# A change to a kernel

A Trainium2 kernel in raw Bass. Each change is traced through the code before it is run; then its result is given, and at the end why.

## The inputs

From the reference program:

~~~python
D_MODEL = 1024
BATCH = 1
SEQ = 256
DEPTH = 2
CHUNK = 64
N_MIXERS = 2
N_CONV_LAYERS = (DEPTH + 1) // 2
N_MLA_LAYERS = DEPTH // 2
D_FF = 2816
FFN_RES_WEIGHT = 0.5
CONV_WIDTH = 31
N_HEADS = 8
QK_NOPE = 128
QK_ROPE = 64
V_HEAD = 128
Q_LORA = 512
KV_LORA = 256
ROPE_THETA = 10000.0
Q_BLOCK = 128
RMS_EPS = 1e-6
POS_OFFSET_MAX = 65536
DEPTH_2 = 1
GRID_W = 64
CTX_LEN = 256
HG_HEADS = 4
HG_DK = 128
HG_DV = 128
HG_KEY = HG_HEADS * HG_DK
HG_VAL = HG_HEADS * HG_DV
HG_CHUNK = 64
ATT_HEADS = 8
ATT_KV_HEADS = 2
ATT_HEAD_DIM = 64
ATT_GROUPS = ATT_HEADS // ATT_KV_HEADS
ATT_Q = ATT_HEADS * ATT_HEAD_DIM
ATT_KV = ATT_KV_HEADS * ATT_HEAD_DIM
ROPE_AXIS_DIM = ATT_HEAD_DIM // 2
N_EXPERTS = 16
EC_CAPACITY_FACTOR = 2
EXPERT_FF = 1024
IN_SPLITS = (HG_KEY, HG_KEY, HG_KEY, HG_VAL, HG_VAL, ATT_Q, ATT_KV, ATT_KV, D_MODEL, D_MODEL)
IN_COLS = 3 * HG_KEY + 2 * HG_VAL + ATT_Q + 2 * ATT_KV + 2 * D_MODEL
N_MOD = 6
NORM_EPS = 1e-6
_drawn_inputs = setup_inputs
def setup_inputs(seed=0):
    out = dict(first_inputs(seed))
    for name, value in second_inputs(seed + 1).items():
        if name != "x":
            out[name + "_2"] = value
    return out
def setup_inputs(seed=0):
    import zlib
    import numpy as np
    out = dict(_drawn_inputs(seed))
    spreads = {}
    factors = {'ffn_norm1': 4.048,
     'mix_norm': 3.57,
     'ffn_norm2': 4.658,
     'conv_norm': 3.602,
     'mla_q_norm': 8.0,
     'mla_kv_norm': 8.0,
     'ctx_2': 4.542,
     'b_mod_2': 3.941,
     'norm2_g_2': 3.02,
     'hg_norm_g_2': 4.694,
     'q_norm_g_2': 8.0,
     'k_norm_g_2': 8.0}
    for name, (base, spread) in spreads.items():
        noise = np.random.default_rng([zlib.crc32(name.encode()), seed]).standard_normal(out[name].shape)
        drawn = base * np.exp(spread * noise) if base else spread * noise
        out[name] = __import__('jax').numpy.asarray(drawn.astype(out[name].dtype))
    for name, factor in factors.items():
        out[name] = (out[name] * factor).astype(out[name].dtype)
    return out
~~~

## The kernel

This version passes the check below. Parts that the changes do not touch are left out, as marked.

~~~python
from contextlib import ExitStack
import numpy as np
import concourse.bass as bass
from concourse import mybir
F32 = mybir.dt.float32
F32R = mybir.dt.float32r
I32 = mybir.dt.int32
U8 = mybir.dt.uint8
BF16 = mybir.dt.bfloat16
ALU = mybir.AluOpType
ACT = mybir.ActivationFunctionType
AX_X = mybir.AxisListType.X
P = 128
D = 1024
KD = D // P
T = 256
# ... lines 17 to 19 left out
SLOTS = 6
SLOT = 2048
# ... lines 22 to 24 left out
MLA_HEADS, NOPE, ROPE, VH = 8, 128, 64, 128
# ... lines 26 to 49 left out
PLACE = [n % SLOTS if n < FOUR_FROM else (n - FOUR_FROM) % 4 for n in range(FIRST["experts"])]
# ... lines 51 to 55 left out
HALF_ROOM = SLOT + 32
# ... lines 57 to 91 left out
ROWS_FIRST = 32
ROWS_A = {"ffn_norm1": 0, "mix_norm": 16, "ffn_norm2": 32, "conv_norm": 48, "mla_q_norm": 56, "mla_kv_norm": 60,
          "final_norm": 62}
N_ROWS_A = 70
ROWS_B = {"c_2": 0, "c_ctx_2": 8, "b_mod_2": 16, "norm1_g_2": 64, "norm2_g_2": 72, "hg_lb_logits_2": 80,
          "hg_norm_g_2": 96, "final_norm_g_2": 100}
N_ROWS_B = 108
CONST = {}
def constant_table():
    p = np.arange(P)
    parts = {
        "ident": np.eye(P),
        "ones": np.ones((P, T)),
        "headsum": (p[:, None] // ATT_HD == p[None, :] // ATT_HD),
    }
    quad = p[:, None] % 32 == np.arange(32)[None, :]
    def rotation(half):
        m = np.zeros((P, P))
        for col in range(P):
            if col % (2 * half) < half:
                m[col + half, col] = -1.0
            else:
                m[col - half, col] = 1.0
        return m
    parts["rope_rot"] = rotation(ROPE // 2)
    parts["axial_rot"] = rotation(ATT_HD // 4)
    rows = np.repeat(np.arange(T // 64, dtype=np.float32), 64)
    cols = np.tile(np.arange(64, dtype=np.float32), T // 64)
    axis_dim = ATT_HD // 2
    freq = (np.float64(10000.0) ** (-np.arange(0, axis_dim, 2) / axis_dim)).astype(np.float32)
    d = p % ATT_HD
    ang = np.where((d // axis_dim == 0)[:, None], rows[None, :], cols[None, :]).astype(np.float32)
    ang = (ang * freq[d % (axis_dim // 2)][:, None]).astype(np.float32)
    parts["axial_cos"] = np.cos(ang.astype(np.float64))
    parts["axial_sin"] = np.sin(ang.astype(np.float64))
    parts["iota"] = np.tile(np.arange(1, CAP + 1), (P, 1))
    parts["group_sum"] = (p[:, None] % 32 == np.arange(EXPERTS)[None, :])
    parts["cond_sel"] = (p[:, None] % 32 == np.arange(2)[None, :])
    parts["mask_rows"] = (p[:, None] == 0) & (p[None, :] < CHUNK)
    parts["mask_cols"] = np.tile(np.where(p < CHUNK, 0.0, MASKED), (P, 1))
    parts["quad"] = quad
    parts["inv_freq"] = (np.float64(10000.0) ** (-2.0 * (p % (ROPE // 2)) / ROPE))[:, None]
    at = 0
    for name, a in parts.items():
        CONST[name] = (at, at + a.shape[1])
        at += a.shape[1]
    return np.concatenate([np.asarray(a, np.float64).astype(np.float32) for a in parts.values()], axis=1)
def level_masks():
    s, t = np.arange(P)[:, None], np.arange(P)[None, :]
    m = [(s // (2 * h) == t // (2 * h)) & (s // h != t // h) for h in LEVELS] + [s == t]
    return np.ascontiguousarray(np.stack(m, axis=1).astype(np.int32))
CONSTANTS = constant_table()
MASKS = level_masks()
TWO_PI = 2.0 * np.pi
PI_A = 6.28125
PI_B = float(np.float32(np.round((TWO_PI - PI_A) * 2.0 ** 20) / 2.0 ** 20))
PI_C = float(np.float32(TWO_PI - PI_A - PI_B))
ROUND_MAGIC = 1.5 * 2.0 ** 23
PI_LIMIT = 3.1415925
def build(nc, x, positions, ffn_norm1, ffn1_w1, ffn1_w3, ffn1_w2, mix_norm, ffn_norm2, ffn2_w1, ffn2_w3, ffn2_w2,
          conv_w_pw1, conv_w_dw, conv_norm, conv_w_pw2, mla_w_a, mla_q_norm, mla_kv_norm, mla_w_uq, mla_w_ukv,
          mla_w_o, final_norm, c_2, ctx_2, c_ctx_2, w_mod_2, b_mod_2, norm1_g_2, norm2_g_2, w_in_2,
          hg_lb_logits_2, hg_norm_g_2, q_norm_g_2, k_norm_g_2, w_branch_a_2, w_branch_b_2, w_out_2, w_router_2,
          w_exp_gate_2, w_exp_up_2, w_exp_down_2, final_norm_g_2, constants, masks, out):
    vectors_a = {"ffn_norm1": ffn_norm1, "mix_norm": mix_norm, "ffn_norm2": ffn_norm2, "conv_norm": conv_norm,
                 "mla_q_norm": mla_q_norm, "mla_kv_norm": mla_kv_norm, "final_norm": final_norm}
    vectors_b = {"c_2": c_2, "c_ctx_2": c_ctx_2, "b_mod_2": b_mod_2, "norm1_g_2": norm1_g_2, "norm2_g_2": norm2_g_2,
                 "hg_lb_logits_2": hg_lb_logits_2, "hg_norm_g_2": hg_norm_g_2, "final_norm_g_2": final_norm_g_2}
    def as_rows(a):
        names = " ".join("abc"[:len(a.shape)])
        flat = a if len(a.shape) == 1 else a.rearrange(f"{names} -> ({names})")
        return flat.rearrange("(r f) -> r f", f=P)
    with ExitStack() as ctx:
        def sb(name, shape, dt=F32):
            return ctx.enter_context(nc.sbuf_tensor(name, shape, dt))
        sems = {}
        def sem(name):
            if name not in sems:
                sems[name] = ctx.enter_context(nc.semaphore(name))
            return sems[name]
# ... lines 172 to 182 stand in the diff
        roots = sb("roots", [P, 4 * T])
        std, rstd = roots[:, 0:2 * T], roots[:, 2 * T:4 * T]
        consts = sb("consts", [P, CONSTANTS.shape[1]])
        mask = sb("mask", [P, len(LEVELS) + 1, P], U8)
        vec_a = sb("vec_a", [P, N_ROWS_A])
        vec_b = sb("vec_b", [P, N_ROWS_B])
        qk_gain = sb("qk_gain", [P, 2])
        w_dw_room = sb("w_dw_room", [P, KD * 32])
        w_dw = w_dw_room[:, 0:2 * CONV_W].rearrange("p (k w) -> p k w", w=CONV_W)
        w_tap = w_dw_room[:, 64:256].rearrange("p (k g m) -> p k g m", g=4, m=8)
        cond_late = w_dw_room[:, :].rearrange("p (k c) -> p k c", c=32)
# ... lines 194 to 199 stand in the diff
        hidden = gated[:, 1, :].rearrange("p (a b t) -> p a b t", a=2, b=2)
        small = sb("small", [P, 64])
        router = sb("router", [P, KD, EXPERTS])
        pos_i = sb("pos_i", [P, T], I32)
        router_g = pos_i[:, :].bitcast(F32).rearrange("p (k e) -> p k e", e=32)
        neg_max, exp_sum, exp_rinv = small[:, 8:10], small[:, 10:12], small[:, 12:14]
        h_root, h_rinv = small[:, 24:26], small[:, 26:28]
        row_gain, eps_sq = small[:, 0:KD], small[:, 30:31]
        router_shift = small[:, 32:32 + EXPERTS]
        pair_gain = small[:, 48:64].rearrange("p (a k) -> p a k", a=2)
        route = std[:, 0:T]
        zero_w = sb("zero_w", [P, 512], BF16)
        eps_col = sb("eps_col", [P, 1])
        lb_tmp = sb("lb_tmp", [P, 3, 2, HG_HEADS])
# ... lines 214 to 220 stand in the diff
        SPLIT_ROOM = (HALF_BUFS - 1) * HALF_ROOM + SLOT
        LOW = ROWS_AT - HALF_BUFS * SLOT - 112
        HID_AT = ROWS_AT + 2 * KD * T
        def split_tensor(name, shape, first):
            return nc.alloc_sbuf_tensor_at(name, shape, F32R, offset=arena_at + 4 * first)
        w_split = split_tensor("w_split", [P, SPLIT_ROOM], LOW)
        x_split = split_tensor("x_split", [P, 2, KD, T], ROWS_AT)
        hid_split = split_tensor("hid_split", [P, 2, 2, 2, T], HID_AT)
        assert LOW + SPLIT_ROOM <= ROWS_AT and HID_AT + 8 * T <= ARENA
        def const(name, rows=P):
            a, b = CONST[name]
            return consts[0:rows, a:b]
        ident, ones = const("ident"), const("ones")
        class Region:
            def __init__(self):
                self.at = 0
            def take(self, *shape, rows=P):
                n = int(np.prod(shape))
                view = arena[0:rows, self.at:self.at + n]
                self.at += n
                assert self.at <= ARENA, self.at
                names = [f"d{i}" for i in range(len(shape))]
                if len(shape) > 1:
                    sizes = dict(zip(names, shape))
                    view = view.rearrange(f"p ({' '.join(names)}) -> p {' '.join(names)}", **sizes)
                return view
        r0 = Region()
        rows_a, rows_b, rows_dw = r0.take(P, rows=N_ROWS_A), r0.take(P, rows=N_ROWS_B), r0.take(D, rows=CONV_W)
        mask_in = r0.take(len(LEVELS) + 1, P).bitcast(I32)
        r1 = Region()
        PAD = CONV_W - 1
        WIDE = T + CONV_W - 3
        conv_in, glu_sig = r1.take(6, PAD + T + 1), r1.take(2, 2 * T)
        shifted_1, shifted_2 = r1.take(2, 4, WIDE), r1.take(2, 4, WIDE)
        cond_pad = r1.take(KD, 32)
        mod_rows = gated[:, 0, :].rearrange("p (r c) -> p r c", r=2)
        conv_acc = xn[:, :, T:2 * T]
        CONV_PLACE = (0, 1, 2, 1)
        def conv_pair(p):
            return conv_in[:, 2 * CONV_PLACE[p]:2 * CONV_PLACE[p] + 2, :]
        kept = nc.dram_tensor("kept", [3, 32, 2, 4, PAD + T + 1], F32).ap()
        x_room = arena[:, ROWS_AT:ROWS_AT + 2 * KD * T]
        shifted_3 = x_room[:, 0:8 * WIDE].rearrange("p (k g t) -> p k g t", k=2, g=4)
        shifted = {1: shifted_1, 2: shifted_2, 3: shifted_3}
        def tap_room(j):
            if j in (2, 3):
                room = arena[:, ARENA - 2048 + 1024 * (j - 2):ARENA - 2048 + 1024 * (j - 1)]
            elif j in (4, 5):
                return squares[:, 4 * (j - 4):4 * (j - 4) + 4, T:2 * T]
            else:
                room = x_room[:, 8 * WIDE:8 * WIDE + 1024] if j == 6 else gated[:, 1, :]
            return room.rearrange("p (g n) -> p g n", g=4)
# ... lines 273 to 279 stand in the diff
        rope_a, rope_b, v_tok = r2.take(5, T), r2.take(5, T), r2.take(TT, MLA_HEADS, VH)
        mla_p, mla_pt = r2.take(3, 384), r2.take(2, 3, P)
        rope_k = r2.take(2, T)
        cos_t, sin_t, ang, turns, pos_f = (r2.take(T) for _ in range(5))
# ... lines 284 to 293 stand in the diff
            if (name, j) == ("mla_o", 1):
                return tail_r[:, :, :]
            if (name, j) in (("mla_a", 0), ("mla_a", 2), ("ukv", 1), ("mla_o", 2)):
                return squares_r[:, :, T:2 * T]
            return gated_r[:, 0:4, :] if (name, j) == ("mla_a", 3) else gated_r[:, :, :]
        def mla_place(name, j, tile):
            place = tile[:, PLACE[FIRST[name] + j], :]
            if name == "uq":
                return place[:, 0:1536].rearrange("p (k a c) -> p k a c", k=4, a=2)[:, :, :, 0:P]
            if (name, j) == ("mla_a", 3):
                if tile is ring_r:
                    return place[:, 512:1536].rearrange("p (k a c) -> p k a c", k=KD, a=2)
                return place[:, 0:512].rearrange("p (k c) -> p k c", c=ROPE).unsqueeze(2).to_broadcast([P, KD, 2, ROPE])
            return place.rearrange("p (k c) -> p k c", c=256)
        def mla_part(view, name, j, o):
            if name == "uq" or (name, j) == ("mla_a", 3):
                return view
            return view[:, 4 * o:4 * o + 4, :] if name == "ukv" else view[:, :, o * P:o * P + P]
        def mla_hi(name, j, o):
            hi = mla_room(name, j)
            if (name, j) == ("mla_a", 3):
                return hi.rearrange("p b (d a c) -> p (b d) a c", a=2, c=ROPE)
            return mla_part(hi.rearrange("p k (a c) -> p k a c", a=2) if name == "uq" else hi, name, j, o)
        r3 = Region()
        hg_q = r3.take(HG_HEADS, T)
        key_f, key_b = r3.take(HG_HEADS, 2 * T), r3.take(HG_HEADS, 2 * T)
        log_f, log_b = r3.take(HG_HEADS, 2 * T), r3.take(HG_HEADS, 2 * T)
        hg_v = r3.take(4, 512)
        att_q, att_k = r3.take(4, T), r3.take(ATT_KV, 2 * T)
        att_v = r3.take(4, P)
# ... lines 324 to 330 stand in the diff
        w_roots = nc.alloc_sbuf_tensor_at("w_roots", [P, KD, P], F32R, offset=roots_at)
        def w_hi(s):
            if s in (14, 16, 18, 20):
                return x_hi[:, :, 0:T]
            own = 0 if s < 12 and s % 2 == 1 or s == 13 else 1
            return w_gates[:, own, :].rearrange("p (k c) -> p k c", k=KD)
        def w_hi_half(s, o):
            if s == 19:
                return w_roots[:, :, :] if o == 0 else w_gates[:, 1, 1024:2048].rearrange("p (k c) -> p k c", k=KD)
            return w_hi(s)[:, :, o * P:o * P + P]
        def w_lo_half(s, o):
            return w_rest[:, PLACE[w_in_slot(s)], :, o * P:o * P + P]
        def w_in_half(s, o):
            return slot(w_in_slot(s)).rearrange("p (k c) -> p k c", k=KD)[:, :, o * P:o * P + P]
        HI_BEFORE = {14: 12, 15: 12, 16: 14, 17: 15, 18: 16, 19: 17, 20: 18}
        hg_gate = gated[:, 0, :].rearrange("p (a t) -> p a t", t=T)
        state0 = gated[:, 1, :].rearrange("p (d h v) -> p d h v", d=2, h=HG_HEADS)
        decay = squares[:, :, :].rearrange("p k t -> p (k t)").rearrange("p (r d h t) -> p r d h t", r=2, d=2, h=HG_HEADS)
        q_lvl = log_f.rearrange("p a t -> p (a t)").rearrange("p (r h t) -> p r h t", r=2, h=HG_HEADS)
        k_lvl = log_b.rearrange("p a t -> p (a t)").rearrange("p (r h t) -> p r h t", r=2, h=HG_HEADS)
        hg_p = tok[:, :, :].rearrange("p s (h t) -> p s h t", h=HG_HEADS)
        key_dec = xn[:, :, 0:T].rearrange("p (d h) t -> p d h t", d=2)
        key_dec_t = decay[:, 1].rearrange("p d h t -> p (d h t)").rearrange("p (d s c) -> p d s c", d=2, s=TT)
        q_dec = decay[:, 0]
        o_sq = decay[:, 1, 0]
        o_hg = decay[:, 1, 1]
        att_rot = q_lvl.rearrange("p r h t -> p (r h t)")
        att_sq = k_lvl.rearrange("p r h t -> p (r h t)")
        att_qr = key_f.rearrange("p a t -> p (a t)")[:, 0:4 * T].rearrange("p (a t) -> p a t", t=T)
        att_kr = key_f.rearrange("p a t -> p (a t)")[:, 4 * T:8 * T].rearrange("p (a t) -> p a t", t=2 * T)
        att_p = key_b.rearrange("p a t -> p (a t)")[:, 0:2048].rearrange("p (r h k) -> p r h k", r=2, h=2)
        att_pt = att_rot[:, 0:2048].rearrange("p (r h k q) -> p r h k q", r=2, h=2, k=4)
        mod_rows_end = key_b.rearrange("p a t -> p (a t)")[:, 0:1024].rearrange("p (r c) -> p r c", r=2)
        att_rinv = pre_c.rearrange("p d h t -> p (d h t)")[:, 0:2048]
        o_att = hg_q
        merged = xn[:, :, 0:T]
        h_sq = tok[:, :, :].rearrange("p s (a t) -> p (s a) t", t=T).rearrange("p (b a) t -> p b a t", a=2)
        def laid(view, *shape):
            names = [f"d{i}" for i in range(len(shape))]
            return view.rearrange(f"p ({' '.join(names)}) -> p {' '.join(names)}", **dict(zip(names, shape)))
        GROUP = 4
        x_exp = laid(arena[:, 0:KD * GROUP * CAP], KD, GROUP * CAP)
        gate_rows = arena[:, 17408:17920]
        aff, slot_tok = (laid(arena[:, a:a + TT * EXPERTS], TT, EXPERTS) for a in (22016, 22048))
        top8 = arena[:, 22080:22088]
        aff_e = laid(att_stat[:, 0:2, :].rearrange("p a b -> p (a b)"), TT, EXPERTS)
        choice = laid(roots[:, :], 4, T)
        gate_e, hid_e = choice[:, 0, :], choice[:, 1, :]
        y_e = choice[:, 2:4, :].rearrange("p a t -> p (a t)")
        work_a, work_b, chosen, slot_t = (choice[:, i, :] for i in range(4))
        spent = consts[:, CONST["headsum"][0]:CONST["axial_sin"][1]]
        picks = laid(spent[:, 0:TT * GROUP * CAP], TT, GROUP * CAP)
        spread_cur = spent[:, 256:512]
        hid_t = laid(spent[:, 512:768], KD, CAP)
        pick_cur = laid(spent[:, 768:832], TT, CAP)
        squares_flat = squares[:, :, :].rearrange("p k t -> p (k t)")
        xn_flat = xn[:, :, :].rearrange("p k t -> p (k t)")
        N_EXPERTS = FIRST["experts"]
        ring_flat = ring[:, :, :].rearrange("p s c -> p (s c)")
        pairs = [arena[:, a:a + 2 * SLOT] for a in (9216, 17920, 5120, 1024)] + [squares_flat] + \
                [ring_flat[:, a * SLOT:(a + 2) * SLOT] for a in (2, 4)] + [arena[:, 13312:13312 + 2 * SLOT]] + \
                [ring_flat[:, 0:2 * SLOT], xn_flat]
        apart = [gated[:, :, :].rearrange("p a c -> p (a c)"), h[:, :, :].rearrange("p k t -> p (k t)")]
        tiles = [pair[:, half * SLOT:half * SLOT + SLOT] for pair in pairs for half in range(2)] + apart
        TILES, LAST_TILE = len(tiles), 12 * EXPERTS - 1
        EARLY_TILES = TILES + 6
        GAIN_TILE = 12 * (EXPERTS - 1)
        gain_row = tiles[GAIN_TILE % TILES][:, 0:D]
        slot_full = [sem(f"slot_full_{i}") for i in range(SLOTS)]
        slot_free = sem("slot_free")
        half_done = sem("half_done")
        def wait_free(sp, n, more=0):
            if PRIOR[n] is not None:
                sp.wait_ge(slot_free, PRIOR[n] + 1 + more)
        def wait_full(pe, n, more=0):
            pe.wait_ge(slot_full[PLACE[n]], 16 * LOADS[n] + more)
        def wait_done(eng, n, more=0):
            if n in HALF:
                eng.wait_ge(half_done, HALF[n] + 2 + more)
            else:
                eng.wait_ge(slot_free, n + 1 + more)
        x_banks = banks(0, 4).rearrange("p (k t) -> p k t", t=T)
        def slot(n):
            return ring[:, PLACE[n], :]
# ... lines 415 to 445 left out
        def _(sp):
# ... lines 447 to 478 left out
            def ffn(f):
# ... lines 480 to 502 left out
                for c in range(first):
                    n = n0 + 2 + 3 * c
                    up(n, w1, c + 1, 0)
                    if n == SLOTS - 1:
# ... lines 507 to 574 left out
            def tile_load(i):
                src = exp_tiles[i % 12 // 2][i // 12][:, i % 2 * SLOT:i % 2 * SLOT + SLOT]
# ... lines 577 to 627 left out
        def _(pe):
# ... lines 629 to 642 left out
                pe.wait_ge(sem("x_split_ready"), X_BEFORE[name] + (pieces or X_PIECES[name]))
# ... lines 644 to 663 left out
                        pe.wait_ge(sem("squares_ready"), SQ_BEFORE[m] + i // per + 1)
# ... lines 665 to 763 left out
                    pe.wait_ge(sem("root_applied"), j // 2 - 1)
# ... lines 765 to 802 left out
            pe.wait_ge(sem("root_applied"), KD // 2)
# ... lines 804 to 814 left out
            pe.wait_ge(sem("squares_ready"), SQ_BEFORE["context"] + 1)
# ... lines 816 to 838 left out
            for j in range(3):
                hi, lo = mla_room("mla_a", j), mla_place("mla_a", j, ring_r)
                for o in range(2):
                    wait_part("mla_a", j, o)
                    c = slice(o * P, o * P + P)
                    for k in range(KD):
                        if j == 0 and o == 0 and k % 2 == 0:
                            wait_x("mla", k // 2 + 1)
                        for w, part in ((hi, 0), (hi, 1), (lo, 0)):
                            last = mm(ps[:, j, o * T:o * T + T], w[:, k, c], mla_x[:, part, k, :],
# ... lines 849 to 859 left out
            for k in range(KD):
                for w, part in ((hi, 0), (hi, 1), (lo, 0)):
                    last = mm(ps[:, 3, 0:T], w[:, k].rearrange("p a c -> p (a c)"), mla_x[:, part, k, :],
# ... lines 863 to 869 left out
            for j in range(4):
# ... lines 871 to 876 left out
                for o in range(2):
                    for k in range(4):
                        w = hi[:, k, o * P:o * P + P]
                        for i, (w, x) in enumerate(((w, lat_hi), (w, lat_lo), (lo[:, k, o, :], lat_hi))):
                            mm(ps[:, b, o * T:o * T + T], w, x[:, k, :], start=(k == 0 and i == 0), stop=(k == 3 and i == 2))
                for k in range(4):
                    for o in range(2):
                        c = k * 384 + 192 * o + NOPE
                        last = mm(ps[64 * o:64 * o + 64, b + 1, 0:T], slot(n)[:, c:c + ROPE], latent_n[:, k, :],
# ... lines 886 to 891 left out
            for j in range(2):
# ... lines 893 to 899 left out
                for o in range(4):
                    for k in range(2):
                        for i, (w, x) in enumerate(((hi, lat_hi), (hi, lat_lo), (lo, lat_hi))):
# ... lines 903 to 906 left out
                for t in range(TT):
                    for k in range(2):
                        for i, (w, x) in enumerate(((hi, lat_hi), (hi, lat_lo), (lo, lat_hi))):
# ... lines 910 to 914 left out
                    pe.wait_ge(sem("root_applied"), KD // 2 + 3)
# ... lines 916 to 947 left out
            def mla_product(j, o, first, end):
                wait_part("mla_o", j, o)
                hi, lo = mla_room("mla_o", j), mla_place("mla_o", j, ring_r)
                for k in range(first, end):
                    for i, (w, x) in enumerate(((hi, o_hi), (hi, o_lo), (lo, o_hi))):
                        last = mm(ps[:, j, o * T:o * T + T], w[:, k, o * P:o * P + P], x[:, k, :],
                                  start=(k == 0 and i == 0), stop=(k == MLA_HEADS - 1 and i == 2))
                return last
            for i in range(MLA_HEADS + 3):
                if i < MLA_HEADS:
# ... lines 958 to 962 left out
                if 2 <= i < MLA_HEADS + 2:
                    mla_turn(i - 2)
                if i == MLA_HEADS + 1:
                    pe.wait_ge(sem("mla_exp"), 2 * (MLA_HEADS - 1))
# ... lines 967 to 970 left out
            pe.wait_ge(sem("mla_out_taken"), MLA_HEADS)
            for j in range(4):
                for o in range(2):
                    last = mla_product(j, o, BEGUN if j == 0 and o == 0 else 0, MLA_HEADS)
# ... lines 975 to 994 left out
            def project(step):
# ... lines 996 to 1013 left out
                if name == "i":
                    wait_rest(s, 1)
                    lo = w_rest[:, PLACE[n], :, :]
                    for t in range(4):
                        for k in range(KD):
                            tokens = slice(t * P, t * P + P)
                            for part, (x_, w_) in enumerate(((x_hi, w_hi(s)), (x_hi, lo), (x_rest, w_hi(s)))):
# ... lines 1021 to 1027 left out
                for o in {"ak": (0,), "av": (1,)}.get(name, (0, 1)):
# ... lines 1029 to 1031 left out
                    for k in range(KD):
# ... lines 1033 to 1035 left out
                        mm(out_, hi, x_hi[:, k, rows], start=(k == 0), stop=False)
                        mm(out_, hi, x_rest[:, k, rows], start=False, stop=False)
                        last = mm(out_, lo, x_hi[:, k, rows], start=False, stop=(k == KD - 1))
# ... lines 1039 to 1211 left out
                pe.wait_ge(sem("squares_ready"), SQ_ALL + 4 + a)
# ... lines 1213 to 1268 left out
            def take(i):
                pe.wait_ge(tile_full(i), tile_count(i))
                return tiles[i % TILES]
            def expert(e):
                group, own = e // GROUP, slice((e % GROUP) * CAP, (e % GROUP) * CAP + CAP)
                final = e == EXPERTS - 1
                def product(m, j, src):
                    w = take(12 * e + 4 * m + j)
# ... lines 1277 to 1334 left out
        def _(act):
# ... lines 1336 to 1339 left out
                fn(squares[:, first:first + k_tiles, 0:n], src, ACT.Square).then_inc(sem("squares_ready"), 1)
# ... lines 1341 to 1365 left out
            def start_products(n0, gain, updates, norm, bank):
# ... lines 1367 to 1372 left out
                for k in range(KD):
# ... lines 1374 to 1383 left out
                    if k % 2 == 1:
                        ins.then_inc(sem("x_hi"), 1)
# ... lines 1386 to 1473 left out
            fn(squares[:, :, T:2 * T], ctx_rows, ACT.Square).then_inc(sem("squares_ready"), 1)
# ... lines 1475 to 1482 left out
            for g in range(4):
# ... lines 1484 to 1486 left out
                fn(x_g, x_g, ACT.Silu).then_inc(sem("x_hi"), 1)
# ... lines 1488 to 1498 left out
            def mla_weights(name, j, parts=(0, 1)):
# ... lines 1500 to 1504 left out
                for o in parts:
                    if o < MLA_PARTS[name, j]:
                        fn(mla_hi(name, j, o), mla_part(mla_place(name, j, ring), name, j, o), ACT.Copy
# ... lines 1508 to 1510 left out
            for k in range(KD):
                if k % 2 == 0:
                    act.wait_ge(sem("h_updated"), 4 * 3 + k // 2 + 1)
                ins = fn(mla_x[:, 0, k, :], h[:, k, :], ACT.Copy, scale=gains("mix_norm", 1)[:, k:k + 1])
                if k % 2 == 1:
                    ins.then_inc(sem("x_hi"), 1)
# ... lines 1517 to 1521 left out
            act.wait_ge(sem("root_applied"), KD // 2 + 1)
            square(latent[:, 0:4, :], 0, T)
# ... lines 1524 to 1527 left out
            fn(lat_hi[:, 0:4, :], latent_n[:, 0:4, :], ACT.Copy).then_inc(sem("x_hi"), 1)
            act.wait_ge(sem("root_applied"), KD // 2 + 2)
            square(latent[:, 4:6, :], 4, T)
# ... lines 1531 to 1533 left out
            fn(lat_hi[:, 4:6, :], latent_n[:, 4:6, :], ACT.Copy).then_inc(sem("x_hi"), 1)
# ... lines 1535 to 1574 left out
            for i in range(MLA_HEADS + 2):
                if i < MLA_HEADS:
# ... lines 1577 to 1584 left out
            act.wait_ge(sem("mla_out"), MLA_HEADS)
# ... lines 1586 to 1598 left out
            for g in range(4):
                act.wait_ge(sem("modulated"), SHIFTED["tokens"] + g + 1)
                fn(x_hi[:, 2 * g:2 * g + 2, T:2 * T], x_in[:, 2 * g:2 * g + 2, :], ACT.Copy).then_inc(sem("x_rounded"), 1)
            for g in range(2):
                fn(x_hi[:, 4 * g:4 * g + 4, 0:T], xn[:, 4 * g:4 * g + 4, 0:T], ACT.Copy).then_inc(sem("x_rounded"), 1)
# ... lines 1604 to 1720 left out
                fn(h_sq[:, piece, :, :], h[:, 2 * piece:2 * piece + 2, :], ACT.Square).then_inc(sem("squares_ready"), 1)
            for a in range(2):
                act.wait_ge(sem("h_updated"), 4 * 7 + a)
                fn(h_sq[:, 3, a, :], h[:, KD - 2 + a, :], ACT.Square).then_inc(sem("squares_ready"), 1)
# ... lines 1725 to 1778 left out
        def _(dve):
# ... lines 1780 to 1808 left out
            def x_lo(name):
                for g in range(4):
                    dve.wait_ge(sem("x_hi"), X_BEFORE[name] + g + 1)
                    hi, lo = (x_split[:, part, 2 * g:2 * g + 2, :] for part in range(2))
                    dve.tensor_tensor(lo, x_in[:, 2 * g:2 * g + 2, :], hi.bitcast(F32), ALU.subtract
                                      ).then_inc(sem("x_split_ready"), 1)
# ... lines 1815 to 1826 left out
            def update(factor, after, slots=None, f=None, los_last=False, rows=x_split):
                def lo(piece):
                    dve.wait_ge(sem("x_hi"), X_BEFORE[after[0]] + piece + 1)
# ... lines 1830 to 1832 left out
                    ins.then_inc(sem("x_split_ready"), 1)
# ... lines 1834 to 1849 left out
            def mla_weights(name, j, parts=(0, 1)):
                for o in parts[:MLA_PARTS[name, j]]:
                    dve.wait_ge(sem("w_hi_ready"), MLA_BEFORE[name, j] + o + 1)
                    dve.tensor_tensor(mla_part(mla_place(name, j, ring_r), name, j, o),
                                      mla_part(mla_place(name, j, ring), name, j, o), mla_hi(name, j, o).bitcast(F32),
# ... lines 1855 to 1859 left out
                dve.wait_ge(sem("squares_ready"), SQ_BEFORE[f"ffn{f}"] + 1)
# ... lines 1861 to 1908 left out
            for piece in range(4):
                if piece == 2:
                    split_lo(FIRST["ffn0"], 0)
                dve.wait_ge(sem("x_hi"), X_BEFORE["ffn0"] + piece + 1)
# ... lines 1913 to 1915 left out
                ins.then_inc(sem("x_split_ready"), 1)
# ... lines 1917 to 1947 left out
                                  ).then_inc(sem("root_applied"), 1)
            def glu(pair):
                dve.wait_ge(sem("root_applied"), pair + 1)
# ... lines 1951 to 2052 left out
            ffn(2, after_slot=FIRST["mla_a"], after=("mla", gains("mix_norm", 1)), rows=mla_x)
# ... lines 2054 to 2057 left out
            dve.wait_ge(sem("squares_ready"), SQ_BEFORE["mla"] + 1)
# ... lines 2059 to 2069 left out
                                  ).then_inc(sem("root_applied"), 1)
            def latent_rest(name, first, end):
                dve.wait_ge(sem("x_hi"), X_BEFORE[name] + 1)
                dve.tensor_tensor(lat_lo[:, first:end, :], latent_n[:, first:end, :], lat_hi[:, first:end, :].bitcast(F32),
                                  ALU.subtract).then_inc(sem("x_split_ready"), 1)
            r = ROWS_A["mla_q_norm"]
            scaled_rows(latent[:, 0:4, :], latent_ps[:, 0:4, :], 4, FIRST["mla_a"] + 1)
            mla_weights("mla_a", 3)
            mla_weights("uq", 0)
            dve.wait_ge(sem("root_applied"), KD // 2 + 1)
            normed("mla_q", latent_n[:, 0:4, :], latent[:, 0:4, :], vec_a[:, r:r + 4], region=T)
            scaled_rows(latent[:, 4:6, :], latent_ps[:, 4:6, :], 2, FIRST["mla_a"] + 2)
# ... lines 2082 to 2084 left out
            dve.wait_ge(sem("root_applied"), KD // 2 + 3)
            normed("mla_kv", latent_n[:, 4:6, :], latent[:, 4:6, :], vec_a[:, r + 4:r + 6])
# ... lines 2087 to 2141 left out
            def mla_take(hd):
                dve.wait_ge(sem("mla_out"), hd + 1)
                step(dve.tensor_copy(o_hi[:, hd, :], ps[:, 5 + hd % 2, 0:T]))
                settle()
                dve.tensor_tensor(o_lo[:, hd, :], ps[:, 5 + hd % 2, 0:T], o_hi[:, hd, :].bitcast(F32), ALU.subtract
                                  ).then_inc(sem("mla_out_taken"), 1)
            for i in range(MLA_HEADS + 3):
                if i < MLA_HEADS:
# ... lines 2150 to 2152 left out
                if 1 <= i <= MLA_HEADS:
# ... lines 2154 to 2172 left out
            def rest_x(piece, k, rows):
                dve.wait_ge(sem("x_rounded"), piece)
                dve.tensor_tensor(x_rest[:, k, rows], xn[:, k, rows], x_hi[:, k, rows].bitcast(F32), ALU.subtract
# ... lines 2176 to 2373 left out
                    dve.wait_ge(sem("squares_ready"), SQ_ALL + 2)
                    step(dve.tensor_tensor(h_sq[:, 0, :, :], h_sq[:, 0, :, :], h_sq[:, 1, :, :], ALU.add))
                    settle()
                    dve.wait_ge(sem("squares_ready"), SQ_ALL + 3)
# ... lines 2378 to 2467 left out
~~~

## The check

Each version is built for the chip and then run in the instruction-level simulator with its race detector on. The run must end, and the outputs must be finite and agree with the reference within bounds. A version can fail by a data race, a semaphore race, a deadlock, NaN or inf, wrong values, a read of memory that it has not written, or a refusal by the build. The simulator fills memory that was never written with NaN and refuses most reads of bytes that still belong to an earlier tile.

## Change 1, to the kernel above

~~~diff
--- before.py
+++ after.py
@@ -172,11 +172,18 @@
         ps = ctx.enter_context(nc.psum_tensor("banks", [P, 8, 512], F32))
         def banks(first, n):
             return ps[:, first:first + n, :].rearrange("p b c -> p (b c)")
+        def start_at(phase):
+            gap = (phase - -(-nc.sbuf_base // 32) * 32) % 128
+            if gap:
+                sb(f"gap_{nc.sbuf_base}", [P, gap // 4])
+        start_at(0)
         ring_at = -(-nc.sbuf_base // 32) * 32
-        ring = sb("ring", [P, SLOTS, SLOT])
+        ring_room = sb("ring", [P, SLOTS * SLOT + 16])
+        ring = ring_room[:, 0:SLOTS * SLOT].rearrange("p (s c) -> p s c", s=SLOTS)
         h = sb("h", [P, KD, T])
         xn_at = -(-nc.sbuf_base // 32) * 32
         xn = sb("xn", [P, KD, 2 * T])
+        start_at(0)
         squares_at = -(-nc.sbuf_base // 32) * 32
         squares = sb("squares", [P, KD, 2 * T])
         roots_at = -(-nc.sbuf_base // 32) * 32
@@ -194,6 +201,7 @@
         mod = sb("mod", [P, N_MOD * KD, 2])
         gain_mod = sb("gain_mod", [P, 4, KD])
         tok = sb("tok", [P, TT, D])
+        start_at(0)
         gated_at = -(-nc.sbuf_base // 32) * 32
         gated = sb("gated", [P, 2, 2 * 512])
         silu_gate = gated[:, 0, :].rearrange("p (a c) -> p a c", a=2)
@@ -214,7 +222,8 @@
         floor = sb("floor", [P, 2, 2, HG_HEADS])
         mla_stat = sb("mla_stat", [P, 4, MLA_HEADS, TT])
         att_stat = sb("att_stat", [P, 4, ATT_HEADS * TT])
-        ARENA = 22136
+        ARENA = 22088
+        start_at(0)
         arena_at = -(-nc.sbuf_base // 32) * 32
         arena = sb("arena", [P, ARENA])
         ROWS_AT = 15944
@@ -273,7 +282,9 @@
         PAIR_BANK = {1: 7, 2: 0, 3: 7}
         mod_rows_late = tok[:, 0, :].rearrange("p (r c) -> p r c", r=2)
         assert max(r0.at, r1.at) <= LOW
+        TAIL_AT = 20032
         r2 = Region()
+        r2.take(32)
         latent, latent_n = r2.take(6, T), r2.take(6, T)
         q_nope, k_nope = r2.take(MLA_HEADS, T), r2.take(MLA_HEADS, T)
         rope_in, o_mla = r2.take(5, T), r2.take(MLA_HEADS, T)
@@ -284,10 +295,10 @@
         ring_r = nc.alloc_sbuf_tensor_at("ring_r", [P, SLOTS, SLOT], F32R, offset=ring_at)
         squares_r = nc.alloc_sbuf_tensor_at("squares_r", [P, KD, 2 * T], F32R, offset=squares_at)
         gated_r = nc.alloc_sbuf_tensor_at("gated_r", [P, KD, 256], F32R, offset=gated_at)
-        tail_r = split_tensor("tail_r", [P, KD, 256], ARENA - 2048)
-        mla_x = split_tensor("mla_x", [P, 2, KD, T], 12 * T)
-        lat_lo, lat_hi = split_tensor("lat_lo", [P, 6, T], 0), split_tensor("lat_hi", [P, 6, T], 33 * T)
-        o_hi, o_lo = squares_r[:, :, 0:T], split_tensor("o_lo", [P, MLA_HEADS, T], 33 * T)
+        tail_r = split_tensor("tail_r", [P, KD, 256], TAIL_AT)
+        mla_x = split_tensor("mla_x", [P, 2, KD, T], 12 * T + 48)
+        lat_lo, lat_hi = split_tensor("lat_lo", [P, 6, T], 16), split_tensor("lat_hi", [P, 6, T], 33 * T + 48)
+        o_hi, o_lo = squares_r[:, :, 0:T], split_tensor("o_lo", [P, MLA_HEADS, T], 33 * T + 48)
         def mla_room(name, j):
             if name == "uq":
                 return tail_r[:, 4 * (j % 2):4 * (j % 2) + 4, :]
@@ -324,7 +335,7 @@
         gates_at = r3.at
         gate_a, gate_b = r3.take(KD, T), r3.take(KD, T)
         pre_x, pre_c = r3.take(2, HG_HEADS, T + 1), r3.take(2, HG_HEADS, T + 1)
-        x_hi = nc.alloc_sbuf_tensor_at("x_hi", [P, KD, 2 * T], F32R, offset=ring_at + 4 * 4 * SLOT)
+        x_hi = nc.alloc_sbuf_tensor_at("x_hi", [P, KD, 2 * T], F32R, offset=ring_at + 4 * (4 * SLOT + 16))
         x_rest = nc.alloc_sbuf_tensor_at("x_rest", [P, KD, 2 * T], F32R, offset=xn_at)
         w_rest = nc.alloc_sbuf_tensor_at("w_rest", [P, 4, KD, 256], F32R, offset=ring_at)
         w_gates = split_tensor("w_gates", [P, 2, SLOT], gates_at)
~~~

### Trace

1. Hunks in order.
- Hunk 1: new `start_at`, which may allocate `gap_*` tensors; `ring` becomes a view of a room 16 floats longer; phase 0 before `ring` and `squares`.
- Hunk 2: phase 0 before `gated`.
- Hunk 3: `ARENA` 22136 to 22088, phase 0 before `arena`.
- Hunk 4: `TAIL_AT = 20032`, and `r2.take(32)` moves every r2 view up by 32 floats.
- Hunk 5: `tail_r`, `mla_x`, `lat_lo`, `lat_hi`, `o_lo` get new arena offsets.
- Hunk 6: `x_hi` moves 16 floats up in the ring room.
- No semaphore, PSUM bank or operand shape changes.

2. `start_at`: with base 0 mod 128 the gap is 0 and nothing is allocated; with 96 the gap is 32 bytes, so `[P, 8]`. The rounded base and 128 are multiples of 32, so `gap // 4` is whole. Each name contains the base, which grows after each allocation, so names stay distinct. Each `*_at` is computed after `start_at`, immediately before its tensor, so alias and tensor agree. `roots_at` is also still recomputed. This closes.

3. Space, in bytes per partition, rounded to 32. Ring 49216, `h` 8192, `xn` 16384, `squares` 16384, `roots` 4096: 94272. `consts` with CAP 32 (which the names at 22016, 22048 and `hid_t` fit) is 1619 columns, 6496: 100768. `mask`, eight planes, 1024; the vectors 288 and 448; `qk_gain` 32; `w_dw_room` 1024; `mod` 384; `gain_mod` 128: 104096. `tok` and `gated` 16384: 120480. `small` 256, `router` 512, `pos_i` 1024, `zero_w` 1024, `eps_col` 32, `lb_tmp` 96, `floor` 64, two stats 512: 124000. Arena 88352: 212352. Gaps before `squares`, `gated` and `arena` come to 64+32+64 = 160, and at most 96 before the ring: 212608. The Trainium skill (SBUF) gives about 208 KiB usable, 212992. It fits, by a few hundred bytes. CAP and the number of levels are inferred, so a little doubt stays.

4. Does the shorter arena hold everything? `HID_AT` = 15944+4096 = 20040, and 20040+2048 = 22088, so `HID_AT + 8 * T <= ARENA` holds with equality. `top8 = arena[:, 22080:22088]` ends at 22088. The pair at 17920 ends at 22016. r3: 9216 after `log_b`, 11264 after `hg_v`, 13312 as `gates_at` (the pair at 13312 agrees), 17408 after the gates, 19464, then 21520 after `pre_c`. `tail_r` ends at 22080. All are inside.

5. r2 by hand: `latent` 32..1568, `latent_n` 1568..3104, `q_nope` 3104..5152, `k_nope` 5152..7200, `rope_in` 7200..8480, `o_mla` 8480..10528, `rope_a` ..11808, `rope_b` ..13088, `v_tok` ..15136, `mla_p` ..16288, `mla_pt` ..17056, `rope_k` ..17568, five rows ..18848. It stays below `TAIL_AT`.

6. `lat_lo` is now 16..1552 and no longer lies exactly over `latent`. Can its first write damage a live half of `latent`? `latent_rest` for tiles 0:4 writes 16..1040; `latent[:, 4:6]` is 1056..1568. Disjoint. The second part writes 1040..1552, hitting the last 16 floats of `latent[:, 3]`, whose last use is `normed("mla_q", latent_n[:, 0:4, :], ...)`, earlier on VectorE and covered by the `x_hi` wait before the write (ScalarE's `lat_hi` copy follows the later `normed("mla_kv", ...)`), and the squares that it waits for. The source `latent_n` starts at 1568. Closed.

7. `mla_x` is 3120..7216. Its start is clear of `latent_n` (3104). Its end runs 16 floats into `rope_in[:, 0]`. Is `rope_in` written while PE reads `mla_x`? The last reads are the matmuls `mla_x[:, part, k, :]` into `ps[:, 3, 0:T]`. The rope inputs come from that bank (key) and from `ps[64 * o:64 * o + 64, b + 1, 0:T]` in the later uq loop. A copy of either result follows those matmuls; the Trainium skill (TensorE) states that matmuls complete in program order. Closed by data dependence.

8. Is `mla_x` written under something live at the end of ffn2? r1: `conv_in` 1722, then 2746, `shifted_1` ..5018, `shifted_2` ..7290, `cond_pad` ..7546. The added end stays inside the old conv data and below `cond_pad`. With r1.at = 7546, the assert on `LOW` allows at most four half buffers, giving `LOW` = 7640 or more. So `w_split` starts above 7216. Closed.

9. `lat_hi` is 8496..10032, above `rope_in` (8480). It is written from `latent_n`, a result of the mla_a products, which PE ran after the ffn2 products that read `w_split`. `o_lo` is 8496..10544 and runs 16 floats into `rope_a[:, 0]`. Only head 7's tile (10288..10544) reaches there, written after `dve.wait_ge(sem("mla_out"), hd + 1)` with hd = 7. By then PE has issued and completed the score products of every head, since head 7's output depends on its own scores and those follow the others in order. The score lines are left out, but head 0's and 1's rope rows are first-tile data and cannot be needed after the last head's output. Heads 0 to 6 of `o_lo` end at 10288. Closed.

10. `tail_r` is 20032..22080. Its first 8 floats lie in `x_split` (..20040). Is that live? ffn2's update goes to `mla_x` (`rows=mla_x`), so `x_split` is last read by ffn2's up products. Before the change `tail_r` covered 20088..22136, over both halves of `hid_split` already, and its writes must follow the last down products, which depend on the up products. The split between its halves moved from 21112 to 21056: the second half now also touches 21056..21064 of hid half 0. Chunk waits of `mla_weights` are left out. The first uq half reached both hid halves before, and the second is issued later on the same engine, so ordering against both exists.

11. `tap_room(2)` and `tap_room(3)` become 20040..21064 and 21064..22088. They start at the end of `x_room`, clear of `shifted_3` and `tap_room(6)` (ending 19240). Room 2 covers exactly hid half 0, room 3 half 1, overlapping a subset of the halves met before (room 2 reached 21112). Closed.

12. `x_hi` covers ring floats 8208..12304; the room is 6*2048+16 = 12304. Exact fit. `w_rest` ends at 8192. Tile k = 3 is 9744..10256, 16 floats into slot 5. Can it hit a slot 5 load still needed? The first writes wait `SHIFTED["tokens"] + g + 1`; those tokens are normed after `ffn(3)`, so every earlier user of slots 4 and 5 is finished, and later w_in slots use `% 4`. Expert tiles 12 and 13 reuse slots 4 and 5; their waits are left out. Each projection loops over all k, so a release after a projection covers both slots.

13. Is `ring` still usable as a view? `ring[:, PLACE..., :]`, `ring[:, :, :].rearrange(...)` and `tile is ring_r` all work on an access pattern, and the merged dims stay contiguous. `w_gates` against r2: half 0 is 13312..15360 over `v_tok` and `mla_p`, half 1 is 15360..17408 over `mla_p`, `mla_pt`, `rope_k`; the shift by 32 adds no new member to either set.

14. Weighing: no fault was found. The riskiest new access is `mla_x` running into `rope_in[:, 0]` (with `o_lo` into `rope_a` beside it), closed by the order of the products that feed `rope_in`. Remaining doubt is the left-out waits for `tail_r` and the expert tiles, and the thin space margin. The forecast is that the version passes.

Verdict before the run: it passes the check (chance of passing: 86 in 100).

### Result

The version passed the check.

## Why change 1 passed

A near version failed with a data race:

~~~text
RaceCondition: Single-core race (core 0)
WRITE(lat_lo_57) without proper synchronization with prior op READ(arena) which is Activation instruction #409, but this WRITE is only synchronized with Activation instructions through #408.
Prior Instruction I-9057 : ACT Activation wait:S[root_applied]>=6 out=[dt.float32@squares_set+2048:[[4096, 128], [512, 2], [1, 256]]] in=[dt.float32@arena_set+1024:[[22088, 128], [1, 512]], 0, 1, 0] func=ActivationFunctionType.Square  update:S[squares_ready]++1
[cut]
~~~

From that version to this one:

~~~diff
--- before.py
+++ after.py
@@ -285,7 +285,6 @@
         TAIL_AT = 20032
         r2 = Region()
-        latent = r2.take(6, T)
         r2.take(32)
-        latent_n = r2.take(6, T)
+        latent, latent_n = r2.take(6, T), r2.take(6, T)
         q_nope, k_nope = r2.take(MLA_HEADS, T), r2.take(MLA_HEADS, T)
         rope_in, o_mla = r2.take(5, T), r2.take(MLA_HEADS, T)
~~~

The easiest place to break is the 16-float offset of `lat_lo`, set by `split_tensor("lat_lo", [P, 6, T], 16)`. The first `latent_rest` call, tiles 0:4, writes arena floats 16 to 1040. It waits for the `x_hi` increment of `fn(lat_hi[:, 0:4, :], ...)`. On ScalarE that copy precedes `square(latent[:, 4:6, :], 4, T)`, so the wait does not cover the square.

Only distance protects that square. `r2.take(32)` stands before `latent, latent_n = r2.take(6, T), r2.take(6, T)`, so `latent[:, 4:6]` is 1056 to 1568, 16 floats past the write's end.

In the near version `latent` is taken first, at 0, and the 32 floats follow it. `latent[:, 4:6]` is then 1024 to 1536 and shares floats 1024 to 1040 with the write. The message names that read: `arena_set+1024`, 512 elements, func Square, waiting `root_applied` at 6, which is `KD // 2 + 2`. The write is to `lat_lo`, synchronized only through the instruction before it; likely the tiles 0:4 call, since the 4:6 call waits for a ScalarE copy issued after the square. The deciding rule, from code and message, is that an overlapping write by another engine needs a wait covering the earlier read.

On a chip. No chip run of this version is shown, and a pass in the simulator leaves that open.

The trace in hindsight. The forecast was right. Step 6 decided it: 16..1040 against 1056..1568 is the separation that the near version loses.

Step 4, "13312 as `gates_at`": likely false. `att_kr` has two tiles of 2T, so the kernel's own `ATT_KV`, whose value is in the left-out lines, is likely 2. That gives 11264+1024+1024+512 = 13824, gates to 17920 and the end at 22032 instead of 21520, still within 22088.

Step 13, "half 0 is 13312..15360", "half 1 is 15360..17408": likely 13824..15872 and 15872..17920. Half 1 then also covers `cos_t` and part of `sin_t`, as it did before the shift.

Steps 9, 10 and 12 lean on left-out lines, step 3 on an inferred CAP. The result settles these and the space for the simulator and build.

To carry over. When an alias is offset from the buffer it overlays, check each partial write against every tile still being read, and whether the write's wait covers that read or only the distance protects it.
